# A change to a kernel

A Trainium2 kernel in Tile. Each change is traced through the code before it is run; then its result is given, and at the end why.

## The inputs

From the reference program:

~~~python
D_MODEL = 1024
BATCH = 1
SEQ = 1024
DEPTH = 2
N_META = 16
MIX_WIDTH = D_MODEL
DIFF_WIDTH = MIX_WIDTH // 2
FOX_WIDTH = MIX_WIDTH - DIFF_WIDTH
DIFF_QK_DIM = 64
DIFF_V_DIM = 2 * DIFF_QK_DIM
DIFF_HEADS = DIFF_WIDTH // DIFF_V_DIM
FOX_HEAD_DIM = 64
FOX_HEADS = FOX_WIDTH // FOX_HEAD_DIM
ROPE_THETA = 10000.0
Q_BLOCK = 128
NORM_EPS = 1e-6
SPLITS = (DIFF_HEADS * 2 * DIFF_QK_DIM, DIFF_HEADS * 2 * DIFF_QK_DIM, DIFF_WIDTH, DIFF_WIDTH,
          FOX_WIDTH, FOX_WIDTH, FOX_WIDTH, FOX_WIDTH, FOX_HEADS)
PROJ_WIDTH = sum(SPLITS)
kernel_name = 'hymba_diff_fox_hybrid'
_drawn_inputs = setup_inputs
def setup_inputs(seed: int = 0) -> dict:
    key = jax.random.key(seed)
    ks = jax.random.split(key, 14)
    f32 = jnp.float32
    x = jax.random.normal(ks[0], (BATCH, SEQ, D_MODEL), f32)
    meta_tokens = jax.random.normal(ks[1], (N_META, D_MODEL), f32)
    norm_g = 1.0 + 0.02 * jax.random.normal(ks[2], (DEPTH, D_MODEL), f32)
    w_in = jax.random.normal(ks[3], (DEPTH, D_MODEL, PROJ_WIDTH), f32) * D_MODEL ** -0.5
    b_forget = (jnp.linspace(1.0, 6.0, FOX_HEADS, dtype=f32)[None, :]
                + 0.1 * jax.random.normal(ks[4], (DEPTH, FOX_HEADS), f32))
    lam_q1 = 0.1 * jax.random.normal(ks[5], (DEPTH, DIFF_QK_DIM), f32)
    lam_k1 = 0.1 * jax.random.normal(ks[6], (DEPTH, DIFF_QK_DIM), f32)
    lam_q2 = 0.1 * jax.random.normal(ks[7], (DEPTH, DIFF_QK_DIM), f32)
    lam_k2 = 0.1 * jax.random.normal(ks[8], (DEPTH, DIFF_QK_DIM), f32)
    subln_g = 1.0 + 0.02 * jax.random.normal(ks[9], (DEPTH, DIFF_WIDTH), f32)
    w_out = jax.random.normal(ks[10], (DEPTH, MIX_WIDTH, D_MODEL), f32) * MIX_WIDTH ** -0.5
    final_g = 1.0 + 0.02 * jax.random.normal(ks[11], (D_MODEL,), f32)
    return {'x': x, 'meta_tokens': meta_tokens, 'norm_g': norm_g, 'w_in': w_in,
            'b_forget': b_forget, 'lam_q1': lam_q1, 'lam_k1': lam_k1, 'lam_q2': lam_q2,
            'lam_k2': lam_k2, 'subln_g': subln_g, 'w_out': w_out, 'final_g': final_g}
def setup_inputs(seed=0):
    import zlib
    import numpy as np
    out = dict(_drawn_inputs(seed))
    spreads = {}
    factors = {'norm_g': 2.963, 'subln_g': 6.469, 'final_g': 2.827}
    for name, (base, spread) in spreads.items():
        noise = np.random.default_rng([zlib.crc32(name.encode()), seed]).standard_normal(out[name].shape)
        drawn = base * np.exp(spread * noise) if base else spread * noise
        out[name] = __import__('jax').numpy.asarray(drawn.astype(out[name].dtype))
    for name, factor in factors.items():
        out[name] = (out[name] * factor).astype(out[name].dtype)
    return out
~~~

## The kernel

This version passes the check below. Lines that stand in the diff are not repeated here, as marked.

~~~python
import math
from contextlib import ExitStack
import numpy as np
import concourse.bass as bass
import concourse.tile as tile
from concourse import mybir
from concourse.masks import make_identity
from concourse.mybir import AxisListType as AX
from concourse._compat import with_exitstack
F32 = mybir.dt.float32
F32R = mybir.dt.float32r
BF16 = mybir.dt.bfloat16
I32 = mybir.dt.int32
AF = mybir.ActivationFunctionType
ALU = mybir.AluOpType
P = 128
NM = 16
SEQ = 1024
L = NM + SEQ
D = 1024
KT = D // P
NB = SEQ // P
# ... lines 23 to 30 stand in the diff
def hybrid_kernel(ctx: ExitStack, tc: tile.TileContext, x, meta, norm_g, w_in, b_forget,
                  lam_q1, lam_k1, lam_q2, lam_k2, subln_g, w_out, final_g, cos_t, sin_t, out):
    nc = tc.nc
    PS = bass.MemoryType.PSUM
    x2 = x[0]
    out2 = out[0]
# ... lines 37 to 43 stand in the diff
    dr = ctx.enter_context(tc.tile_pool(name="dr", bufs=1, space=bass.MemoryType.DRAM))
    ps_j = ctx.enter_context(tc.tile_pool(name="ps_j", bufs=2, space=PS))
    ps_s = ctx.enter_context(tc.tile_pool(name="ps_s", bufs=3, space=PS))
    ps_t = ctx.enter_context(tc.tile_pool(name="ps_t", bufs=2, space=PS))
    ps_o = ctx.enter_context(tc.tile_pool(name="ps_o", bufs=1, space=PS))
    def f32(ap):
        return ap.bitcast(F32) if ap.dtype == F32R else ap
    def dma(dst, src):
        nc.sync.dma_start(out=f32(dst), in_=f32(src))
    def pj(nm="pj"):
        return ps_j.tile([P, 512], F32, name=nm, tag="pj")
    def pss():
        return ps_s.tile([P, 512], F32, name="pss")
    def pt():
        return ps_t.tile([P, 512], F32, name="pt")
    def po():
        return ps_o.tile([P, 512], F32, name="po")
    def st(name):
        return big.tile([P, L], F32, name=name, tag="st", bufs=ST)
    def et(name):
        return big.tile([P, L], F32, name=name, tag="e", bufs=4)
    def q2t(name, dt=F32R):
        return big.tile([P, L], dt, name=name, tag="q2", bufs=2)
    ident = const.tile([P, P], F32, name="ident")
    make_identity(nc, ident)
    identb = const.tile([P, P], BF16, name="identb")
    make_identity(nc, identb)
    mask = const.tile([P, P], BF16, name="mask")
    nc.gpsimd.memset(mask, 0.0)
    nc.gpsimd.affine_select(out=mask, in_=mask, compare_op=ALU.is_ge, fill=NEG, base=0,
                            pattern=[[-1, P]], channel_multiplier=1)
    ones = const.tile([P, P], F32, name="ones")
    nc.vector.memset(ones, 1.0)
    epst = const.tile([P, 1], F32, name="epst")
    nc.vector.memset(epst, EPS)
    rawm_d = const.tile([P, 96], F32, name="rawm_d")
    nc.vector.memset(rawm_d, 0.0)
    nlam = const.tile([P, DEPTH], F32, name="nlam")
    gsc = const.tile([P, DEPTH, 4], F32, name="gsc")
    bft = const.tile([8, DEPTH], F32, name="bft")
    dma(bft, b_forget.rearrange("l h -> h l"))
    dma(gsc, subln_g.rearrange("l (h p) -> p l h", p=P))
    lamv = big.tile([P, 4, DEPTH, 64], F32, name="lamv", tag="st", bufs=ST)
    for i, v in enumerate((lam_q1, lam_k1, lam_q2, lam_k2)):
        dma(lamv[:, i], bcast_rows(v, P))
    lamp = big.tile([P, 2, DEPTH, 64], F32, name="lamp", tag="st", bufs=ST)
    nc.vector.tensor_tensor(out=lamp, in0=lamv[:, 0::2], in1=lamv[:, 1::2], op=ALU.mult)
    lams = const.tile([P, 2, DEPTH], F32, name="lams")
    nc.vector.tensor_reduce(out=lams, in_=lamp, axis=AX.X, op=ALU.add)
    nc.scalar.activation(lams, lams, AF.Exp)
    nc.vector.tensor_tensor(out=nlam, in0=lams[:, 1], in1=lams[:, 0], op=ALU.subtract)
    for l in range(DEPTH):
        li = 0.8 - 0.6 * math.exp(-0.3 * l)
        nc.vector.tensor_scalar(out=nlam[:, l:l + 1], in0=nlam[:, l:l + 1], scalar1=-li, scalar2=None, op0=ALU.add)
        nc.vector.tensor_scalar(out=gsc[:, l], in0=gsc[:, l], scalar1=0.5 * (1.0 - li), scalar2=None, op0=ALU.mult)
    XTh = const.tile([P, KT, L], F32R, name="XTh")
    XTl = const.tile([P, KT, L], F32R, name="XTl")
    h1 = dr.tile([L, D], F32, name="h1")
    ms = [dr.tile([P, L], F32, name=f"ms{j}") for j in range(8)]
    augq = dr.tile([8, 4, L], F32, name="augq")
    augk = dr.tile([8, 4, L], F32, name="augk")
    onesr = big.tile([8, L], F32R, name="onesr", tag="st", bufs=ST)
    nc.vector.tensor_copy(onesr[:, 0:512], ones[0:8, 0:1].broadcast_to([8, 512]))
    nc.vector.tensor_copy(onesr[:, 512:L], ones[0:8, 0:1].broadcast_to([8, L - 512]))
    for r in (0, 1):
        dma(augq[:, r], onesr)
        dma(augk[:, 2 + r], onesr)
    def blk(b):
        return (0, NM) if b == 0 else (NM + P * (b - 1), P)
    def rsqrt(dst, v, n, m, tmp):
        iy = dst[:n, :m].bitcast(I32)
        nc.vector.tensor_scalar(out=iy, in0=v[:n, :m].bitcast(I32), scalar1=1, scalar2=None,
                                op0=ALU.logical_shift_right)
        nc.vector.tensor_scalar(out=iy, in0=iy, scalar1=-1.0, scalar2=1597463007.0, op0=ALU.mult, op1=ALU.add)
        for _ in range(3):
            nc.vector.scalar_tensor_tensor(out=tmp[:n, :m], in0=dst[:n, :m], scalar=-0.5, in1=dst[:n, :m],
                                           op0=ALU.mult, op1=ALU.mult)
            nc.vector.tensor_tensor(out=tmp[:n, :m], in0=tmp[:n, :m], in1=v[:n, :m], op=ALU.mult)
            nc.vector.scalar_tensor_tensor(out=dst[:n, :m], in0=tmp[:n, :m], scalar=1.5, in1=dst[:n, :m],
                                           op0=ALU.add, op1=ALU.mult)
    def rms_rows(hb, n, gb, dst):
        ss = sm.tile([P, 8], F32, name="ss", tag="ss", bufs=4)
        nc.scalar.activation(dst[:n], hb[:n], AF.Square, accum_out=ss[:n, 0:1])
        nc.vector.tensor_scalar(out=ss[:n, 1:2], in0=ss[:n, 0:1], scalar1=1.0 / D, scalar2=EPS,
                                op0=ALU.mult, op1=ALU.add)
        rsqrt(ss[:, 2:3], ss[:, 1:2], n, 1, ss[:, 3:4])
        nc.vector.scalar_tensor_tensor(out=dst[:n], in0=hb[:n], scalar=ss[:n, 2:3], in1=gb[:n],
                                       op0=ALU.mult, op1=ALU.mult)
    def build_u(b, hb, gb):
        t0, n = blk(b)
        u = st("u")
        rms_rows(hb, n, gb, u[:, :D])
        for a in range(2):
            ps = pt()
            psv = ps[:, :4 * n].rearrange("p (k t) -> p k t", k=4)
            for k in range(4):
                nc.tensor.transpose(psv[:, k], u[:n, (4 * a + k) * P:(4 * a + k + 1) * P], ident[:n, :n])
            hv = XTh[:, 4 * a:4 * a + 4, t0:t0 + n]
            nc.scalar.copy(hv, psv)
            nc.vector.tensor_tensor(out=XTl[:, 4 * a:4 * a + 4, t0:t0 + n], in0=psv,
                                    in1=hv.bitcast(F32), op=ALU.subtract)
# ... lines 145 to 186 stand in the diff
            A.append(a)
            B.append(b)
        xl = st("xl")
        e = st("fe")
        for t0, n in CH_ALL:
            ps = pj()
# ... lines 193 to 199 stand in the diff
            nc.vector.scalar_tensor_tensor(out=xl[0:8, t0:t0 + n], in0=ps[0:8, :n], scalar=bft[:, l:l + 1],
                                           in1=e[0:8, t0:t0 + n], op0=ALU.add, op1=ALU.add)
            yield 16 * n / 2370.0
        X, E = xl[0:8], e[0:8]
        t = st("ft")[0:8]
        ln = st("fln")[0:8]
        nc.scalar.activation(E, X, AF.Abs)
        nc.scalar.activation(E, E, AF.Exp, scale=-1.0)
        nc.vector.tensor_scalar(out=t, in0=E, scalar1=1.0, scalar2=None, op0=ALU.add)
        nc.scalar.activation(ln, t, AF.Ln)
        nc.vector.tensor_scalar(out=t, in0=t, scalar1=-1.0, scalar2=None, op0=ALU.add)
        nc.vector.tensor_tensor(out=E, in0=E, in1=t, op=ALU.subtract)
        nc.scalar.activation(t, ln, AF.Exp, scale=-1.0)
        nc.vector.tensor_tensor(out=E, in0=E, in1=t, op=ALU.mult)
        nc.vector.tensor_tensor(out=E, in0=E, in1=ln, op=ALU.add)
        nc.vector.scalar_tensor_tensor(out=X, in0=X, scalar=0.0, in1=E, op0=ALU.min, op1=ALU.subtract)
        nc.vector.memset(t, 1.0)
        nc.vector.tensor_tensor_scan(out=ln, data0=t, data1=X, initial=0.0, op0=ALU.mult, op1=ALU.add)
        ch = st("ch")[0:8].bitcast(F32R)
        cl = st("cl")[0:8].bitcast(F32R)
        nc.vector.tensor_copy(ch, ln)
        nc.vector.tensor_tensor(out=cl, in0=ln, in1=ch.bitcast(F32), op=ALU.subtract)
        dma(augq[:, 2], ch)
        dma(augq[:, 3], cl)
        nh = st("nh")[0:8].bitcast(F32R)
        nl = st("nl")[0:8].bitcast(F32R)
        nc.vector.tensor_scalar(out=nh, in0=ch.bitcast(F32), scalar1=-1.0, scalar2=None, op0=ALU.mult)
        nc.vector.tensor_scalar(out=nl, in0=cl.bitcast(F32), scalar1=-1.0, scalar2=None, op0=ALU.mult)
        dma(augk[:, 0], nh)
        dma(augk[:, 1], nl)
        yield 0.0
    class Unit:
        pass
    def unit_cols(j):
        base = (128 * j) if j < 4 else (2048 + 128 * (j - 4))
        return base, base + 512, base + 1024, base + 1536
    def unit_proj(l, j, U, tabs):
        diff = j < 4
        cq, ck, cv, _ = unit_cols(j)
        tq = 0 if l == 0 else NM
        ch_q = CH_ALL if l == 0 else CH_REAL
        U.diff, U.j, U.l, U.tq = diff, j, l, tq
        lowhalf, tophalf = slice(0, 64), slice(64, 128)
        halves = (lowhalf, tophalf)
        def project(col, chunks, t_lo, scale, split):
            if not diff:
                def ev(ps, t0, n):
                    split(ps, 0, scale, t0, n)
                yield from proj(l, col, chunks, ev)
                return
            raw = st("raw")
            def ev(ps, t0, n):
                nc.scalar.activation(raw[:, t0:t0 + n], ps[:, :n], AF.Copy, scale=scale)
            yield from proj(l, col, chunks, ev)
            sw = st("sw")
            for a, b in ((0, 32), (32, 0), (64, 96), (96, 64)):
                dma(sw[a:a + 32, t_lo:], raw[b:b + 32, t_lo:])
            nc.vector.tensor_tensor(out=raw[:, t_lo:], in0=raw[:, t_lo:], in1=tabs[0][:, t_lo:], op=ALU.mult)
            nc.gpsimd.tensor_tensor(out=sw[:, t_lo:], in0=sw[:, t_lo:], in1=tabs[1][:, t_lo:], op=ALU.mult)
            nc.vector.tensor_tensor(out=raw[:, t_lo:], in0=raw[:, t_lo:], in1=sw[:, t_lo:], op=ALU.add)
            split(raw, t_lo, 1.0, t_lo, L - t_lo)
        def sub(dst, src, scale, hi):
            if scale == 1.0:
                nc.vector.tensor_tensor(out=dst, in0=src, in1=hi.bitcast(F32), op=ALU.subtract)
            else:
                nc.vector.scalar_tensor_tensor(out=dst, in0=src, scalar=scale, in1=hi.bitcast(F32),
                                               op0=ALU.mult, op1=ALU.subtract)
        def hi_part(dst, src, scale):
            if scale == 1.0:
# ... lines 269 to 358 stand in the diff
        if W <= 512:
            chs = [(0, W)]
        elif W <= 1024:
            chs = [(0, W // 2), (W // 2, W // 2)]
        else:
# ... lines 364 to 378 stand in the diff
            nc.vector.tensor_reduce(out=s[:, c:c + 1], in_=ps[:, :n], axis=AX.X, op=ALU.max, negate=True)
            pts.append((ps, c0, n))
        nch = len(chs)
        if nch > 1:
            nc.vector.tensor_reduce(out=s[:, 0:1], in_=s[:, 0:nch], axis=AX.X, op=ALU.min)
        for c, (ps, c0, n) in enumerate(pts):
            nc.scalar.activation(E[:, c0:c0 + n], ps[:, :n], AF.Exp, bias=s[:, 0:1], accum_out=s[:, 4 + c:5 + c])
        if nch > 1:
            nc.vector.tensor_reduce(out=s[:, 4:5], in_=s[:, 4:4 + nch], axis=AX.X, op=ALU.add)
        nc.vector.reciprocal(out=s[:, 7:8], in_=s[:, 4:5])
        return E, s[:, 7:8], W
    def probs(U, hd, i):
        if U.diff:
            E1, r1, W = scores(U, 0, i)
            E2, r2, _ = scores(U, 1, i)
            nc.vector.tensor_tensor(out=r2, in0=r2, in1=nlam[:, U.l:U.l + 1], op=ALU.mult)
            nc.gpsimd.tensor_scalar(out=E2[:, :W], in0=E2[:, :W], scalar1=r2, scalar2=1.0, op0=ALU.mult, op1=ALU.mult)
            nc.vector.scalar_tensor_tensor(out=E1[:, :W], in0=E1[:, :W], scalar=r1, in1=E2[:, :W],
                                           op0=ALU.mult, op1=ALU.add)
            return E1
        E, r, W = scores(U, hd, i)
        nc.gpsimd.tensor_scalar(out=E[:, :W], in0=E[:, :W], scalar1=r, scalar2=1.0, op0=ALU.mult, op1=ALU.mult)
        return E
    def finish_o(U, hd, ps, t0, n):
        OT = U.OT
        if U.diff:
            nc.scalar.copy(OT[:, t0:t0 + n], ps[:, :n])
            sq = ptp.tile([P, 256], F32, name="sq", tag="pm")
            nc.scalar.activation(sq[:, :n], ps[:, :n], AF.Square)
            pq = pt()
            nb = (n + P - 1) // P
            for b in range(nb):
                w = min(n, P)
                nc.tensor.matmul(pq[0:w, b:b + 1], lhsT=sq[:, P * b:P * b + w], rhs=ones[:, 0:1], start=True, stop=True)
            c0 = 0 if n < P else 1 + (t0 - NM) // P
            nc.vector.tensor_scalar(out=U.vr[0:w, 0, c0:c0 + nb], in0=pq[0:w, 0:nb], scalar1=1.0 / P, scalar2=EPS,
                                    op0=ALU.mult, op1=ALU.add)
        else:
            a = 64 * hd
            b = 64 - a
            tmp = ptp.tile([P, 256], F32, name="otmp", tag="pm")
            nc.scalar.copy(tmp[a:a + 64, :n], ps[b:b + 64, :n])
            nc.vector.tensor_tensor(out=OT[a:a + 64, t0:t0 + n], in0=ps[a:a + 64, :n], in1=tmp[a:a + 64, :n],
                                    op=ALU.add)
    def split_pt(ps, hi, lo):
        nc.scalar.copy(hi, ps)
        nc.vector.tensor_tensor(out=lo, in0=ps, in1=hi.bitcast(F32), op=ALU.subtract)
    def pv_meta(U, hd, o, pm, n, first, last):
        kk = 96 if U.diff else 64
        nc.tensor.matmul(o[:, :n], lhsT=U.Vm[0:kk, hd, :], rhs=pm[0:kk, :n], start=first, stop=last)
    def split_meta(U, ps, n):
        pm = ptp.tile([96, 256], F32R, name="pm")
        nc.scalar.copy(pm[0:32, :n], ps[0:32, :n])
        b = 32
        if U.diff:
            nc.scalar.copy(pm[32:64, :n], ps[0:32, :n])
            b = 64
        nc.vector.tensor_tensor(out=pm[b:b + 32, :n], in0=ps[0:32, :n], in1=pm[0:32, :n].bitcast(F32),
                                op=ALU.subtract)
        return pm
    def pv(U, hd, o, kb, hi, lo, last):
        if U.diff:
            nc.tensor.matmul(o[:, :256], lhsT=U.V[:, kb, 0, :], rhs=hi, start=False, stop=False)
            nc.tensor.matmul(o[:, :256], lhsT=U.V[:, kb, 1, :], rhs=hi, start=False, stop=False)
            nc.tensor.matmul(o[:, :256], lhsT=U.V[:, kb, 0, :], rhs=lo, start=False, stop=last)
        else:
            nc.tensor.matmul(o[:, :256], lhsT=U.V[:, kb, hd, :], rhs=hi, start=False, stop=False)
            nc.tensor.matmul(o[:, :256], lhsT=U.V[:, kb, hd, :], rhs=lo, start=False, stop=last)
# ... lines 447 to 459 stand in the diff
        for m in range(2):
            nc.scalar.activation(pm2[:, m, 0:16], sv[:, m], AF.Exp, bias=s[0:16, m:m + 1],
                                 accum_out=s[0:16, 2 + m:3 + m])
        nc.vector.reciprocal(out=s[0:16, 4:6], in_=s[0:16, 2:4])
        if U.diff:
            nc.vector.tensor_tensor(out=s[0:16, 5:6], in0=s[0:16, 5:6], in1=nlam[0:16, U.l:U.l + 1], op=ALU.mult)
        for m in range(2):
            nc.vector.tensor_scalar(out=pm2[:, m, 0:16], in0=pm2[:, m, 0:16], scalar1=s[0:16, 4 + m:5 + m],
                                    scalar2=None, op0=ALU.mult)
        if U.diff:
            nc.vector.tensor_tensor(out=pm2[:, 0, 0:16], in0=pm2[:, 0, 0:16], in1=pm2[:, 1, 0:16], op=ALU.add)
        for hd in range(1 if U.diff else 2):
            ps = pt()
            nc.tensor.transpose(ps[0:32, 0:16], pm2[:, hd], ident[0:16, 0:16])
            pm = split_meta(U, ps, 16)
            o = po()
            pv_meta(U, hd, o, pm, 16, True, True)
            finish_o(U, hd, o, 0, 16)
    def attend(U, park):
        U.OT = big.tile([P, L], F32, name="OT", tag="ot", bufs=2)
        if U.diff:
            U.vr = sm.tile([P, 3, 12], F32, name="vr_", tag="subn", bufs=2)
        if U.l == 0:
            attend_meta(U)
            yield 1.0
        nh = 1 if U.diff else 2
        for c in range(4):
            for hd in range(nh):
                P0 = probs(U, hd, 2 * c)
                yield (1 + U.diff) * (NM + P * (2 * c + 1)) * 2 / 2370.0
                P1 = probs(U, hd, 2 * c + 1)
                yield (1 + U.diff) * (NM + P * (2 * c + 2)) * 2 / 2370.0
                o = po()
                ps = pt()
                nc.tensor.transpose(ps[0:32, 0:P], P0[:, 0:32], ident)
                nc.tensor.transpose(ps[0:32, P:2 * P], P1[:, 0:32], ident)
                pm = split_meta(U, ps, 256)
                pv_meta(U, hd, o, pm, 256, True, False)
                for g in range(c):
                    ps = pt()
                    for a in range(2):
                        k0 = NM + (2 * g + a) * P
                        for b, PP in enumerate((P0, P1)):
                            nc.tensor.transpose(ps[:, (2 * a + b) * P:(2 * a + b + 1) * P], PP[:, k0:k0 + P], ident)
                    hi = ptp.tile([P, 512], F32R, name="pth", bufs=3)
                    lo = ptp.tile([P, 512], F32R, name="ptl", bufs=2)
                    split_pt(ps, hi, lo)
                    for a in range(2):
                        sl = slice(256 * a, 256 * a + 256)
                        pv(U, hd, o, 2 * g + a, hi[:, sl], lo[:, sl], False)
                    yield 1.2
                ps = pt()
                k0 = NM + 2 * c * P
                nc.tensor.transpose(ps[:, 0:P], P0[:, k0:k0 + P], ident)
                nc.tensor.transpose(ps[:, P:2 * P], P1[:, k0:k0 + P], ident)
                nc.tensor.transpose(ps[:, 2 * P:3 * P], P1[:, k0 + P:k0 + 2 * P], ident)
                hi = ptp.tile([P, 512], F32R, name="pth", bufs=3)
                lo = ptp.tile([P, 512], F32R, name="ptl", bufs=2)
                nc.gpsimd.memset(hi[:, 0:P].bitcast(F32), 0.0)
                nc.gpsimd.memset(lo[:, 0:P].bitcast(F32), 0.0)
                split_pt(ps[:, 0:3 * P], hi[:, P:4 * P], lo[:, P:4 * P])
                pv(U, hd, o, 2 * c, hi[:, P:3 * P], lo[:, P:3 * P], False)
                hv = hi.rearrange("p (a t) -> p a t", t=P)[:, 0::3, :]
                lv = lo.rearrange("p (a t) -> p a t", t=P)[:, 0::3, :]
                pv(U, hd, o, 2 * c + 1, hv, lv, True)
                finish_o(U, hd, o, NM + 256 * c, 256)
                yield 1.2
        tq = U.tq
        OT = U.OT
        if U.diff:
            if U.l == 0:
                rsqrt(U.vr[:, 1], U.vr[:, 0], NM, 1, U.vr[:, 2])
            rsqrt(U.vr[:, 1, 1:9], U.vr[:, 0, 1:9], P, 8, U.vr[:, 2, 1:9])
            dg = et("dg")
            if U.l == 0:
                nc.vector.memset(dg[:, 0:NM], 0.0)
                nc.vector.tensor_scalar(out=dg[0:NM, 0:NM], in0=ident[0:NM, 0:NM], scalar1=U.vr[0:NM, 1, 0:1],
                                        scalar2=None, op0=ALU.mult)
            for b in range(NB):
                nc.vector.tensor_scalar(out=dg[:, NM + P * b:NM + P * b + P], in0=ident,
                                        scalar1=U.vr[:, 1, 1 + b:2 + b], scalar2=None, op0=ALU.mult)
            for t0, n in (CH_ALL if U.l == 0 else CH_REAL):
                ps = pt()
                nc.tensor.matmul(ps[:, :n], lhsT=ones, rhs=dg[:, t0:t0 + n], start=True, stop=True)
                nc.vector.scalar_tensor_tensor(out=OT[:, t0:t0 + n], in0=OT[:, t0:t0 + n],
                                               scalar=gsc[:, U.l, U.j:U.j + 1],
                                               in1=ps[:, :n], op0=ALU.mult, op1=ALU.mult)
                yield 0.5
        if park:
            dma(ms[U.j][:, tq:], OT[:, tq:])
    def drain(g):
        for _ in g:
            pass
    def weave(ga, gb, ta, tb):
        a = b = 0.0
        da = db = False
        while not (da and db):
            if not da and (db or a / ta <= b / tb):
                try:
                    a += next(ga)
                except StopIteration:
                    da = True
            else:
                try:
                    b += next(gb)
                except StopIteration:
                    db = True
    gb = st("gb")[:, :D]
    dma(gb, bcast_rows(norm_g[0], P))
    for b in range(NB + 1):
        t0, n = blk(b)
        hb = et("hb")[:, :D]
        dma(hb[:n], meta if b == 0 else x2[P * (b - 1):P * b])
        build_u(b, hb, gb)
    for l in range(DEPTH):
        tabs = (q2t("cos", F32), q2t("sin", F32))
        dma(tabs[0], cos_t)
        dma(tabs[1], sin_t)
        units = [Unit() for _ in range(8)]
        drain(unit_proj(l, 0, units[0], tabs))
        drain(forget(l))
        for j in range(8):
            if j < 7:
                drain(attend(units[j], j >= 4))
                drain(unit_proj(l, j + 1, units[j + 1], tabs))
                if j < 4:
                    drain(unit_gate(l, units[j], False))
            else:
                drain(attend(units[j], False))
                for jj in range(4, 8):
                    drain(unit_gate(l, units[jj], jj < 7))
        tq = 0 if l == 0 else NM
        for j in range(8):
            mt = st("mt")
            dma(mt[:, tq:], ms[j][:, tq:])
# ... lines 595 to 602 stand in the diff
            raw = st("wor")
            dma(raw[:, :D], w_out[l, P * k:P * k + P, :])
            pair = []
# ... lines 606 to 612 stand in the diff
        gb = st("gb")[:, :D]
        dma(gb, bcast_rows(norm_g[l + 1] if l + 1 < DEPTH else final_g, P))
        blocks = list(range(NB + 1)) if l == 0 else list(range(1, NB + 1))
        for b in blocks:
            t0, n = blk(b)
            hb = st("hb")[:, :D]
            if l == 0:
                dma(hb[:n], meta if b == 0 else x2[P * (b - 1):P * b])
            else:
                dma(hb[:n], h1[t0:t0 + n])
            m0 = t0
            for hf in range(2):
                ps = pj() if hf == 0 else pss()
                cnt = 0
                for k in range(KT):
                    for w, xx in ((0, XTh), (1, XTh), (0, XTl)):
                        nc.tensor.matmul(ps, lhsT=xx[:, k, m0:m0 + P], rhs=wo[k][w][:, 512 * hf:512 * hf + 512],
                                         start=(cnt == 0), stop=(cnt == 23))
                        cnt += 1
                nc.vector.tensor_tensor(out=hb[:n, 512 * hf:512 * hf + 512], in0=ps[:n],
                                        in1=hb[:n, 512 * hf:512 * hf + 512], op=ALU.add)
            if l == 0:
                if b > 0:
                    dma(h1[t0:t0 + n], hb[:n])
                build_u(b, hb, gb)
            else:
                o = st("fo")[:, :D]
                rms_rows(hb, n, gb, o)
                dma(out2[P * (b - 1):P * b], o)
_INS = ['x', 'meta_tokens', 'norm_g', 'w_in', 'b_forget', 'lam_q1', 'lam_k1', 'lam_q2', 'lam_k2',
        'subln_g', 'w_out', 'final_g']
_OUTS = [((1, SEQ, D), 'float32')]
def rope_tables():
    half = 32
    inv = (np.float32(10000.0) ** (-np.arange(half, dtype=np.float32) / np.float32(half))).astype(np.float32)
    ang = (np.arange(L, dtype=np.float32)[:, None] * inv[None, :]).astype(np.float32).astype(np.float64)
    cos = np.cos(ang).astype(np.float32).T
    sin = np.sin(ang).astype(np.float32).T
    return (np.ascontiguousarray(np.concatenate([cos, cos, cos, cos])),
            np.ascontiguousarray(np.concatenate([-sin, sin, -sin, sin])))
def kernel(**inputs):
    import concourse.bacc as _bacc
    from concourse.bass_utils import run_bass_kernel_spmd as _run
    nc = _bacc.Bacc("TRN2", target_bir_lowering=False, num_devices=1)
    arrays, args = {}, []
    named = [(n, np.ascontiguousarray(inputs[n])) for n in _INS]
    cos, sin = rope_tables()
    named += [("rope_cos", cos), ("rope_sin", sin)]
    for name, a in named:
        arrays[f"in_{name}_dram"] = a
        args.append(nc.dram_tensor(f"in_{name}_dram", a.shape, mybir.dt.from_np(a.dtype), kind="ExternalInput").ap())
    for i, (shape, dtype) in enumerate(_OUTS):
        dt = mybir.dt.from_np(np.dtype(dtype))
        args.append(nc.dram_tensor(f"out_{i}_dram", shape, dt, kind="ExternalOutput").ap())
    with tile.TileContext(nc) as tc:
        hybrid_kernel(tc, *args)
    r = _run(nc, [arrays], core_ids=[0])
    return r.results[0]["out_0_dram"]
~~~

## The check

Each version is built for the chip and then run in the instruction-level simulator with its race detector on. The run must end, and the outputs must be finite and agree with the reference within bounds. A version can fail by a data race, a semaphore race, a deadlock, NaN or inf, wrong values, a read of memory that it has not written, or a refusal by the build. The simulator fills memory that was never written with NaN and refuses most reads of bytes that still belong to an earlier tile. Tile gives a tile its slot at its first write; tiles of one tag take their slots in the order in which the code first writes them, while other ready work may be reordered; a deadlock over slots is found when the kernel is built.

## Change 1, to the kernel above

~~~diff
--- before.py
+++ after.py
@@ -23,8 +23,7 @@
 NEG = -1.0e30
 EPS = 1e-6
 DEPTH = 2
-WR = 2
-ST = 5
+ST = 4
 def bcast_rows(ap, n):
     return bass.AP(tensor=ap.tensor, offset=ap.offset, ap=[[0, n]] + list(ap.ap))
 @with_exitstack
@@ -37,7 +36,7 @@
     const = ctx.enter_context(tc.tile_pool(name="const", bufs=1))
     wp = ctx.enter_context(tc.tile_pool(name="wp", bufs=3))
     vp = ctx.enter_context(tc.tile_pool(name="vp", bufs=2))
-    stk = ctx.enter_context(tc.tile_pool(name="stk", bufs=3))
+    stk = ctx.enter_context(tc.tile_pool(name="stk", bufs=2))
     big = ctx.enter_context(tc.tile_pool(name="big", bufs=4))
     ptp = ctx.enter_context(tc.tile_pool(name="ptp", bufs=2))
     sm = ctx.enter_context(tc.tile_pool(name="sm", bufs=6))
@@ -145,42 +144,43 @@
     def load_w(l, col):
         his, los = [], []
         for hf in range(2):
-            raw = wp.tile([P, 4, P], F32, name="wraw", tag="wraw", bufs=WR)
-            dma(raw, w_in[l, 512 * hf:512 * hf + 512, col:col + P].rearrange(
-                "(k p) c -> p k c", p=P))
-            hi = wp.tile([P, 4, P], F32R, name="whi", tag="whi")
-            nc.gpsimd.tensor_scalar(out=hi, in0=raw, scalar1=1.0, scalar2=1.0, op0=ALU.mult, op1=ALU.mult)
-            lo = wp.tile([P, 4, P], F32R, name="wlo", tag="wlo")
-            nc.gpsimd.tensor_tensor(out=lo, in0=raw, in1=hi.bitcast(F32), op=ALU.subtract)
-            his.append(hi)
-            los.append(lo)
+            raw = wp.tile([P, 4, P], F32, name="wraw", tag="wraw", bufs=2)
+            dma(raw, w_in[l, 512 * hf:512 * hf + 512, col:col + P].rearrange("(k p) c -> p k c", p=P))
+            for qt in range(2):
+                r = raw[:, 2 * qt:2 * qt + 2]
+                hi = wp.tile([P, 2, P], F32R, name="whi", tag="whi", bufs=6)
+                nc.gpsimd.tensor_scalar(out=hi, in0=r, scalar1=1.0, scalar2=1.0, op0=ALU.mult, op1=ALU.mult)
+                lo = wp.tile([P, 2, P], F32R, name="wlo", tag="wlo", bufs=6)
+                nc.gpsimd.tensor_tensor(out=lo, in0=r, in1=hi.bitcast(F32), op=ALU.subtract)
+                his.append(hi)
+                los.append(lo)
         return his, los
     CH_ALL = [(0, 348), (348, 346), (694, 346)]
     CH_REAL = [(NM, 512), (NM + 512, 512)]
+    CH_BLK = [(0, NM + 2 * P), (NM + 2 * P, 3 * P), (NM + 5 * P, 3 * P)]
     def proj(l, col, chunks, evac):
         his, los = load_w(l, col)
         for t0, n in chunks:
             ps = pj(f"pj_{l}_{col}")
             cnt = 0
-            for hf in range(2):
-                for k in range(4):
-                    kk = 4 * hf + k
-                    for w, xx in ((his[hf], XTh), (los[hf], XTh), (his[hf], XTl)):
-                        nc.tensor.matmul(ps[:, :n], lhsT=w[:, k, :], rhs=xx[:, kk, t0:t0 + n],
-                                         start=(cnt == 0), stop=(cnt == 23))
-                        cnt += 1
+            for k in range(KT):
+                hi, lo = his[k // 2][:, k % 2, :], los[k // 2][:, k % 2, :]
+                for w, xx in ((hi, XTh), (lo, XTh), (hi, XTl)):
+                    nc.tensor.matmul(ps[:, :n], lhsT=w, rhs=xx[:, k, t0:t0 + n],
+                                     start=(cnt == 0), stop=(cnt == 23))
+                    cnt += 1
             evac(ps, t0, n)
             yield 24 * n / 2370.0
     def forget(l):
-        raw = wp.tile([P, KT, 8], F32, name="wf", tag="wraw", bufs=WR)
+        raw = wp.tile([P, KT, 8], F32, name="wf", tag="wraw", bufs=2)
         dma(raw, w_in[l, :, 4096:4104].rearrange("(k p) c -> p k c", p=P))
         A, B = [], []
-        for hf in range(2):
-            a = wp.tile([P, 4, P], F32R, name="wfa", tag="whi")
-            b = wp.tile([P, 4, P], F32R, name="wfb", tag="wlo")
+        for qt in range(4):
+            a = wp.tile([P, 2, P], F32R, name="wfa", tag="whi", bufs=6)
+            b = wp.tile([P, 2, P], F32R, name="wfb", tag="wlo", bufs=6)
             nc.gpsimd.memset(a.bitcast(F32), 0.0)
             nc.gpsimd.memset(b.bitcast(F32), 0.0)
-            r = raw[:, 4 * hf:4 * hf + 4]
+            r = raw[:, 2 * qt:2 * qt + 2]
             nc.vector.tensor_copy(a[:, :, 0:8], r)
             nc.vector.tensor_tensor(out=a[:, :, 32:40], in0=r, in1=a[:, :, 0:8].bitcast(F32), op=ALU.subtract)
             nc.vector.tensor_copy(b[:, :, 32:40], r)
@@ -193,7 +193,7 @@
             cnt = 0
             for kk in range(KT):
                 for w, xx in ((A, XTh), (B, XTl)):
-                    nc.tensor.matmul(ps[:, :n], lhsT=w[kk // 4][:, kk % 4, :], rhs=xx[:, kk, t0:t0 + n],
+                    nc.tensor.matmul(ps[:, :n], lhsT=w[kk // 2][:, kk % 2, :], rhs=xx[:, kk, t0:t0 + n],
                                      start=(cnt == 0), stop=(cnt == 15))
                     cnt += 1
             nc.scalar.copy(e[0:8, t0:t0 + n], ps[32:40, :n])
@@ -269,90 +269,95 @@
                 nc.scalar.copy(dst, src)
             else:
                 nc.scalar.activation(dst, src, AF.Copy, scale=scale)
-        U.Ka = [stk.tile([P, L], F32R, name="ka") for _ in range(2)]
-        U.Kb = [stk.tile([P, L], F32R, name="kb") for _ in range(2)]
+        U.K1 = [stk.tile([P, L], F32R, name=f"k{m}") for m in range(2)]
         def split_k(src, c0, scale, t0, n):
             for m in range(2):
-                s = halves[m]
-                x = src[s, c0:c0 + n]
-                hi = U.Ka[m][s, t0:t0 + n]
+                x = src[halves[m], c0:c0 + n]
+                hi = U.K1[m][halves[m], t0:t0 + n]
                 hi_part(hi, x, scale)
-                d = s if diff else lowhalf
-                sub(U.Kb[m][d, t0:t0 + n], x, scale, hi)
+                sub(U.K1[m][halves[1 - m], t0:t0 + n], x, scale, hi)
         yield from project(ck, CH_ALL, 0, 1.0, split_k)
-        for m in range(2):
-            dma(U.Ka[m][halves[1 - m]], U.Ka[m][halves[m]])
-            if diff:
-                dma(U.Kb[m][halves[1 - m]], U.Kb[m][halves[m]])
-            else:
-                dma(U.Kb[m][64:68], augk[2 * (j - 4) + m])
-        U.Q1 = [stk.tile([P, L], F32R, name="q1") for _ in range(2)]
+        U.Qa = [stk.tile([P, L], F32R, name=f"qa{m}") for m in range(2)]
+        if diff:
+            ql = stk.tile([P, L], F32R, name="ql", tag="ql")
+            U.Qb = [ql[halves[m]] for m in range(2)]
+            U.Kb = [U.K1[m][halves[m]] for m in range(2)]
+            lo_at = halves
+        else:
+            k2 = [stk.tile([P, L], F32R, name="k2a", tag="ql"), q2t("k2b")]
+            q2 = [st("q2").bitcast(F32R) for m in range(2)]
+            for m in range(2):
+                dma(k2[m][0:64], U.K1[m][halves[m]])
+                dma(k2[m][64:68], augk[2 * (j - 4) + m])
+                dma(q2[m][64:68, tq:], augq[2 * (j - 4) + m, :, tq:])
+            U.Qb = [q2[m][0:68] for m in range(2)]
+            U.Kb = [k2[m][0:68] for m in range(2)]
+            lo_at = (lowhalf, lowhalf)
         def split_q(src, c0, scale, t0, n):
             for m in range(2):
                 x = src[halves[m], c0:c0 + n]
-                hi = U.Q1[m][halves[m], t0:t0 + n]
+                hi = U.Qa[m][halves[m], t0:t0 + n]
                 hi_part(hi, x, scale)
-                sub(U.Q1[m][halves[1 - m], t0:t0 + n], x, scale, hi)
+                sub((ql if diff else q2[m])[lo_at[m], t0:t0 + n], x, scale, hi)
         yield from project(cq, ch_q, tq, 0.125, split_q)
-        if diff:
-            U.Q2 = U.Q1
-        else:
-            U.Q2 = [q2t("q2") for _ in range(2)]
-            for m in range(2):
-                dma(U.Q2[m][0:64, tq:], U.Q1[m][halves[m], tq:])
-                dma(U.Q2[m][64:68, tq:], augq[2 * (j - 4) + m, :, tq:])
-        vr = st("vr")
-        def evv(ps, t0, n):
-            nc.scalar.activation(vr[:, t0:t0 + n], ps[:, :n], AF.Copy, scale=1.0 if diff else 0.5)
-        yield from proj(l, cv, CH_ALL, evv)
+        for m in range(2):
+            dma(U.Qa[m][halves[1 - m], tq:], U.Qa[m][halves[m], tq:])
         V = vp.tile([P, NB, 2, P], F32R, name="V")
         V4 = V.rearrange("p b a (c d) -> p b (a c) d", d=64)
-        for g in range(2):
+        Vm = vp.tile([96, 2, P], F32R, name="Vm")
+        def evv(ps, t0, n):
+            vr = big.tile([P, 512], F32, name="vr", tag="ck", bufs=2)
+            nc.scalar.activation(vr[:, :n], ps[:, :n], AF.Copy, scale=1.0 if diff else 0.5)
+            tok = t0
+            if t0 == 0:
+                rm3 = rawm_d.rearrange("p (r c) -> p r c", r=3)
+                for r in ((0, 1, 2) if diff else (0, 1)):
+                    nc.vector.tensor_copy(rm3[:, r, 0:NM], vr[:, 0:NM])
+                ps = pj("vt")
+                nc.tensor.transpose(ps[0:96, 0:P], rawm_d, ident)
+                if diff:
+                    nc.scalar.copy(Vm[:, 0, :], ps[0:96, 0:P])
+                    nc.vector.tensor_tensor(out=Vm[32:64, 0, :], in0=ps[32:64, 0:P],
+                                            in1=Vm[32:64, 0, :].bitcast(F32), op=ALU.subtract)
+                else:
+                    Vm4 = Vm.rearrange("p a (c d) -> p (a c) d", d=64)
+                    src = ps[0:96, 0:P].rearrange("p (m d) -> p m d", m=2)
+                    nc.scalar.copy(Vm4[:, 0::3, :], src)
+                    nc.vector.tensor_tensor(out=Vm4[:, 1:3, :], in0=src, in1=Vm4[:, 0::3, :].bitcast(F32),
+                                            op=ALU.subtract)
+                tok = NM
+            b0 = (tok - NM) // P
+            nb = (t0 + n - tok) // P
             ps = pj("vt")
-            psv = ps.rearrange("p (b d) -> p b d", b=4)
-            for b in range(4):
-                t0 = NM + (4 * g + b) * P
-                nc.tensor.transpose(psv[:, b], vr[:, t0:t0 + P], ident)
+            for b in range(nb):
+                o = tok + b * P - t0
+                nc.tensor.transpose(ps[:, b * P:(b + 1) * P], vr[:, o:o + P], ident)
             if diff:
-                hv, lv, src = V[:, 4 * g:4 * g + 4, 0, :], V[:, 4 * g:4 * g + 4, 1, :], psv
+                hv, lv = V[:, b0:b0 + nb, 0, :], V[:, b0:b0 + nb, 1, :]
+                src = ps[:, :nb * P].rearrange("p (b d) -> p b d", d=P)
             else:
-                hv, lv = V4[:, 4 * g:4 * g + 4, 0::3, :], V4[:, 4 * g:4 * g + 4, 1:3, :]
-                src = ps.rearrange("p (b m d) -> p b m d", b=4, m=2)
+                hv, lv = V4[:, b0:b0 + nb, 0::3, :], V4[:, b0:b0 + nb, 1:3, :]
+                src = ps[:, :nb * P].rearrange("p (b m d) -> p b m d", m=2, d=64)
             nc.scalar.copy(hv, src)
             nc.vector.tensor_tensor(out=lv, in0=src, in1=hv.bitcast(F32), op=ALU.subtract)
-        rawm = rawm_d
-        rm3 = rawm.rearrange("p (r c) -> p r c", r=3)
-        for r in ((0, 1, 2) if diff else (0, 1)):
-            nc.vector.tensor_copy(rm3[:, r, 0:NM], vr[:, 0:NM])
-        ps = pj("vt")
-        nc.tensor.transpose(ps[0:96, 0:P], rawm, ident)
-        Vm = vp.tile([96, 2, P], F32R, name="Vm")
-        if diff:
-            nc.scalar.copy(Vm[:, 0, :], ps[0:96, 0:P])
-            nc.vector.tensor_tensor(out=Vm[32:64, 0, :], in0=ps[32:64, 0:P], in1=Vm[32:64, 0, :].bitcast(F32),
-                                    op=ALU.subtract)
-        else:
-            Vm4 = Vm.rearrange("p a (c d) -> p (a c) d", d=64)
-            src = ps[0:96, 0:P].rearrange("p (m d) -> p m d", m=2)
-            nc.scalar.copy(Vm4[:, 0::3, :], src)
-            nc.vector.tensor_tensor(out=Vm4[:, 1:3, :], in0=src, in1=Vm4[:, 0::3, :].bitcast(F32), op=ALU.subtract)
+        yield from proj(l, cv, CH_BLK, evv)
         U.V, U.Vm = V, Vm
     def unit_gate(l, U, from_dram):
         tq = U.tq
         cz = unit_cols(U.j)[3]
-        gate = big.tile([P, L], F32, name="gate", tag="gate", bufs=1)
-        def evz(ps, t0, n):
-            nc.scalar.activation(gate[:, t0:t0 + n], ps[:, :n], AF.Tanh, scale=0.5)
-            nc.vector.scalar_tensor_tensor(out=gate[:, t0:t0 + n], in0=gate[:, t0:t0 + n], scalar=1.0,
-                                           in1=ps[:, :n], op0=ALU.add, op1=ALU.mult)
-        yield from proj(l, cz, CH_ALL if l == 0 else CH_REAL, evz)
         if from_dram:
-            OT = st("otl")
+            OT = big.tile([P, L], F32, name="otl", tag="ot", bufs=2)
             dma(OT[:, tq:], ms[U.j][:, tq:])
         else:
             OT = U.OT
-        nc.vector.tensor_tensor(out=gate[:, tq:], in0=OT[:, tq:], in1=gate[:, tq:], op=ALU.mult)
-        dma(ms[U.j][:, tq:], gate[:, tq:])
+        def evz(ps, t0, n):
+            gt = big.tile([P, 512], F32, name="gt", tag="ck", bufs=2)
+            nc.scalar.activation(gt[:, :n], ps[:, :n], AF.Tanh, scale=0.5)
+            nc.vector.scalar_tensor_tensor(out=gt[:, :n], in0=gt[:, :n], scalar=1.0,
+                                           in1=ps[:, :n], op0=ALU.add, op1=ALU.mult)
+            nc.vector.tensor_tensor(out=OT[:, t0:t0 + n], in0=OT[:, t0:t0 + n], in1=gt[:, :n], op=ALU.mult)
+        yield from proj(l, cz, CH_ALL if l == 0 else CH_REAL, evz)
+        dma(ms[U.j][:, tq:], OT[:, tq:])
     def scores(U, m, i):
         t = NM + P * i
         W = NM + P * (i + 1)
@@ -364,15 +369,14 @@
             chs = [(0, 348), (348, 346), (694, 346)]
         s = sm.tile([P, 8], F32, name="sst", tag="sst", bufs=8)
         E = et("E")
-        kq = P if U.diff else 68
         pts = []
         for c, (c0, n) in enumerate(chs):
             ps = pss()
             nn = max(n, 256)
-            nc.tensor.matmul(ps[:, :nn], lhsT=U.Q1[m][:, t:t + P], rhs=U.Ka[m][:, c0:c0 + nn],
+            nc.tensor.matmul(ps[:, :nn], lhsT=U.Qa[m][:, t:t + P], rhs=U.K1[m][:, c0:c0 + nn],
                              start=True, stop=False)
             last = c == len(chs) - 1
-            nc.tensor.matmul(ps[:, :nn], lhsT=U.Q2[m][0:kq, t:t + P], rhs=U.Kb[m][0:kq, c0:c0 + nn],
+            nc.tensor.matmul(ps[:, :nn], lhsT=U.Qb[m][:, t:t + P], rhs=U.Kb[m][:, c0:c0 + nn],
                              start=False, stop=not last)
             if last:
                 nc.tensor.matmul(ps[:, n - P:n], lhsT=identb, rhs=mask, start=False, stop=True)
@@ -447,13 +451,12 @@
     def attend_meta(U):
         ps = pss()
         s = sm.tile([P, 8], F32, name="sst", tag="sst", bufs=8)
-        kq = P if U.diff else 68
         pm2 = sm.tile([16, 2, 32], F32, name="pm2", tag="pm2", bufs=2)
         nc.vector.memset(pm2, 0.0)
         for m in range(2):
             r = ps[:, 16 * m:16 * m + 16]
-            nc.tensor.matmul(r, lhsT=U.Q1[m][:, 0:P], rhs=U.Ka[m][:, 0:NM], start=True, stop=False)
-            nc.tensor.matmul(r, lhsT=U.Q2[m][0:kq, 0:P], rhs=U.Kb[m][0:kq, 0:NM], start=False, stop=False)
+            nc.tensor.matmul(r, lhsT=U.Qa[m][:, 0:P], rhs=U.K1[m][:, 0:NM], start=True, stop=False)
+            nc.tensor.matmul(r, lhsT=U.Qb[m][:, 0:P], rhs=U.Kb[m][:, 0:NM], start=False, stop=False)
             nc.tensor.matmul(r, lhsT=identb, rhs=mask[:, 0:NM], start=False, stop=True)
         sv = ps[0:16, 0:32].rearrange("p (m k) -> p m k", m=2)
         nc.vector.tensor_reduce(out=s[0:16, 0:2], in_=sv, axis=AX.X, op=ALU.max, negate=True)
@@ -595,8 +598,8 @@
             nc.scalar.copy(XTh[:, j, tq:], mt[:, tq:])
             nc.vector.tensor_tensor(out=XTl[:, j, tq:], in0=mt[:, tq:], in1=XTh[:, j, tq:].bitcast(F32),
                                     op=ALU.subtract)
-        slots = [("q1", stk)] * 3 + [("ka", stk)] * 3 + [("kb", stk)] * 3 + [("e", big)] * 4 + [("q2", big)] * 2 + [("gate", big)]
-        nb_ = {"q1": 3, "ka": 3, "kb": 3, "e": 4, "q2": 2, "gate": 1}
+        slots = [(t, stk) for t in ("k0", "k1", "qa0", "qa1", "ql") for _ in range(2)] + [("q2", big)] * 2 + [("e", big)] * 4
+        nb_ = {"e": 4}
         wo = []
         si = 0
         for k in range(KT):
@@ -606,7 +609,7 @@
             for _ in range(2):
                 tg, pl = slots[si]
                 si += 1
-                pair.append(pl.tile([P, L], F32R, name=f"wo_{tg}", tag=tg, bufs=nb_[tg]))
+                pair.append(pl.tile([P, L], F32R, name=f"wo_{tg}", tag=tg, bufs=nb_.get(tg, 2)))
             nc.scalar.copy(pair[0][:, :D], raw[:, :D])
             nc.gpsimd.tensor_tensor(out=pair[1][:, :D], in0=raw[:, :D], in1=pair[0][:, :D].bitcast(F32), op=ALU.subtract)
             wo.append(pair)
~~~

### Trace

1. Hunks.
- `ST` 5→4 (tag `st`); `WR` inlined as 2.
- `stk` bufs 3→2.
- `load_w`, `proj`, `forget`: weight tiles become `[P,2,P]`, tags `whi`/`wlo` with bufs 6, index `k // 2`, `k % 2`; `CH_BLK` added.
- `unit_proj`: `K1` (tags k0, k1) holds hi/lo; `Qa` (qa0, qa1) holds hi twice; `ql` (tag ql); fox units get `k2` (ql, q2) and `q2` (two `st` tiles); V is split per chunk through `vr` (tag ck) and `pj("vt")`.
- `unit_gate`: `otl` moves to tag `ot`, `gt` uses tag ck, `OT` is gated in place.
- `scores`, `attend_meta`: new operands.
- `slots` for `wo` are renamed.

2. Weight tiles. One `load_w` holds 4 `whi` and 4 `wlo` tiles, and `forget` holds 4 + 4. Both fit in 6 slots. For k=0, 5, 7 the operand is `his[0][:,0]`, `his[2][:,1]`, `his[3][:,1]`. These are rows hf·4+qt·2+i = 0, 5, 7, so the contraction index agrees.

3. Tag `st` in `forget` with four slots: is a fifth tile needed while four are live? First writes go `fe`, `xl`, `ft`, `fln`, which fills all four. `ch` is written by `tensor_copy(ch, ln)` and needs a release. `xl`, `ft` and `fe` are last read at or before the scan, so three slots free up. `ch` and `cl` take two, with `fln` still live. `nh` takes the third, and `nl` takes the slot of `fln`, released after the subtract into `cl`. No cycle forms.

4. Tag `st` elsewhere. Diff `project` holds `raw` and `sw`, two tiles. Fox units hold two `q2` tiles through `attend`, which allocates nothing under `st`. The next unit's two `q2` tiles use the other two slots. The output stage holds `gb`, `hb`, `u` or `fo`, three at least. The preamble holds `lamv`, `lamp`, `onesr`, which release once their own readers finish. Four slots are enough.

5. Tag `q2` (2 slots). `tabs` takes both at the layer start and is last read in `unit_proj(l,3)`. Unit 4's `k2b` comes later in program order and feeds nothing that unit 3's rope needs. Units 4 to 7 then use one slot each. The `wo` pair follows the last `attend`. The next layer's `tabs` waits for the `wo` matmuls, which do not depend on it.

6. Tag `ql` and the k/qa tags (2 slots). Each unit allocates one tile per tag, dead after its `attend`. Unit j+2's first write waits on `attend(j)`, earlier in program order.

7. Tag `ot` (2 slots) now shared with `otl`: can unit 7's `OT` starve the gates? Units 0 to 3 hold `OT` until `unit_gate(j)`, which precedes `attend(j+1)`. Units 4 to 6 release after the park `dma(ms[U.j][:, tq:], OT[:, tq:])`. OT7 holds one slot until the last gate. `otl` for 4, 5, 6 rotate through the other slot, each released by its own store to `ms`. The allocator draws from a free pool, so `otl5` takes the slot `otl4` left rather than OT7's. Gate 5's weight loads do not block the release: with `otl5`'s load queued on sync after the store of `otl4`, the order is that of the program. No deadlock follows.

8. PSUM tag `pj` (2 banks) inside `evv`. Chunk 0: projection tile A is live, and `activation(vr[:, :n], ps[:, :n])` is its only reader. The meta `vt` tile takes bank B. The second `vt` takes A once the copy ends. The parameter `ps` is rebound only after that read. Chunk 1's projection tile waits for B, released by the `Vm` writes. Each wait points backwards in program order.

9. `CH_BLK` = (0,272), (272,384), (656,384), ending at 1040, each n ≤ 512.
- Chunk 0: tok=16, b0=0, nb=256/128=2, o=16, 144; reads end at 272.
- Chunk 1: b0=2, nb=3, o=0, 128, 256.
- Chunk 2: b0=5, nb=3.
Blocks 0 to 7 of `V` are all written, and `src` covers only the `nb * P` written columns. The `Vm` code runs once, after `vr[:, 0:NM]` exists. In fox units block 2 of `rawm_d` keeps data from unit 3, written under the same name, and `pv_meta` reads only `0:64`.

10. Score arithmetic. `K1[m]` has hi in `halves[m]` and lo in the other half. `Qa[m]` has q-hi in both halves after the DMA. The first matmul gives qh·kh + qh·kl. In diff units the second is `ql[halves[m]]` against `K1[m][halves[m]]`, which is ql·kh over 64 rows. The old form also carried ql·kl, a product of two residuals and negligible. In fox units `q2[m][0:64]` is q-lo and `k2[m][0:64]` is k-hi. Rows 64:68 pair augq (1,1,ch,cl) with augk (nh,nl,1,1), which gives c_q − c_k.

11. Legality of the diff second matmul. For m=1 both `lhsT` and `rhs` start at partition 64, with K=64. The Trainium skill, "TensorE: Matmul & The Clock Gate", requires the row tile position to match the operands' start partition at 0/32/64/96, and 64 qualifies for both. Could row tiles collide in one bank? The Trainium skill, "PSUM — Partial Sum Buffer", says two writes from different row tiles of one tiling mode into one bank × quadrant collide. In `scores` each 64-row matmul sits between full 128-row matmuls, and m=0 and m=1 use separate `pss()` tiles. In `attend_meta` one bank receives the row-0 tile (m=0) and the row-64 tile (m=1). Between them stand the m=0 mask matmul and the m=1 `Qa` matmul, both 128 rows wide and sharing array rows with each tile. Matmuls start and complete in program order, so these two separate the tiles. This is the thinnest margin in the change.

12. Partition starts in `sub`. For `split_k` with diff and m=0, inputs `raw[0:64]` and `hi` at 0:64 share a start, and only the output moves to 64:128. For m=1 both start at 64. In fox units `x` is in PSUM, with one SBUF input. Two SBUF inputs never start in different quadrants.

13. Unwritten reads. At l=1, `Qa`, `ql` and `q2` are written from column 16, and `scores` reads `t:t+P` with t ≥ 16. `attend_meta` runs only at l=0, where tq=0. `K1` and `k2` are written over all of L, covering `nn` = 256 at i=0. `q2` rows 0:68 are all written: DMA for 64:68, `sub` for 0:64. The tile `st("q2").bitcast(F32R)` is written and read under the same name. `evz` touches `OT[:, t0:t0+n]` from tq, as written by `finish_o` or the reload. `augq` rows 2 and 3 come from `forget(l)`, before unit 4.

14. `wo` slots: 10 + 2 + 4 = 16 tiles for 8 pairs, with bufs 2 and 4 equal to each tag's size. All 16 can be live together, and at this stage nothing else allocates these tags.

15. Space in 4160-byte tiles. `stk` goes 9→10, `st` 5→4, `gate` 1→0, net −4160 B. `ck` adds 2×2048 B. `whi`/`wlo` stay at 6144 B each. The total falls by 64 B, so the build has room.

16. Weighing. No slot cycle, unwritten read or index error was found, and the arithmetic loses only ql·kl. The riskiest new access is the 64-row matmul at partition 64 sharing a bank in `attend_meta`. The mask matmul `lhsT=identb, rhs=mask[:, 0:NM]` and the following full-row matmul close it. The version is forecast to pass.

Verdict before the run: it passes the check (chance of passing: 72 in 100).

### Result

The version failed with a data race.

~~~text
PsumBankConflict: PSUM bank conflict (core 0): PE WRITE(pss_918) and the earlier PE WRITE(pss_918) both use PSUM bank 2, partitions 0-31, and nothing orders them: the earlier instruction is PE instruction #347 and engine PE is only synchronized with PE instructions through #313. PSUM collision: two Tensor Engine matmuls from different row tiles (stationary operands at SBUF partitions 0 and 64, tiling mode 64x128) write the same PSUM bank quadrant (partitions 0-127 and 0-127) without ordering. The PE array runs different row tiles of one tiling mode concurrently; on trn2 this is NRT error 1004 (PSUM_COLLISION) at 4 or more fp32 columns per matmul and silently wrong sums at 1-2 columns.
Prior Instruction I-923 :  PE Matmult out=[dt.float32@pss_918_set:[[512, 128], [1, 16]]] in=[dt.float32r@k0_445_set:[[1040, 64], [1, 16]], dt.float32r@ql_560_set:[[1040, 64], [1, 128]]] start_tensor_calc=False stop_tensor_calc=False tile_size=(64, 128) tile_position=(0, 0) 
Current Instruction I-926 :  PE Matmult out=[dt.float32@pss_918_set+16:[[512, 128], [1, 16]]] in=[dt.float32r@k1_446_set+66560:[[1040, 64], [1, 16]], dt.float32r@ql_560_set+66560:[[1040, 64], [1, 128]]] start_tensor_calc=False stop_tensor_calc=False tile_size=(64, 128) tile_position=(64, 0) 
~~~

## Trying a fix

The message sets I-923 against I-926, two TensorE writes into `pss_918`. I-923 writes columns 0 to 15 from `k0_445`/`ql_560` at partition 0; I-926 writes columns 16 to 31 from `k1_446`/`ql_560` at partition 64. These are the m=0 and m=1 `U.Qb`/`U.Kb` matmuls of `attend_meta`. `U.Qb = [ql[halves[m]] for m in range(2)]`, with its `U.Kb` twin, made them 64-row tiles. Step 11 met this pair but took the two full-row matmuls between them for a separator; program order gives no such wait, since PE is synchronized only through #313 while the earlier write is #347. A repair can keep row tiles 0 and 64 out of one bank. `scores` already gives each m its own `pss()` tile, so `attend_meta` should too, keeping the compact operands.

~~~diff
--- before.py
+++ after.py
@@ -450,17 +450,18 @@
             nc.tensor.matmul(o[:, :256], lhsT=U.V[:, kb, hd, :], rhs=lo, start=False, stop=last)
     def attend_meta(U):
-        ps = pss()
+        sv = []
         s = sm.tile([P, 8], F32, name="sst", tag="sst", bufs=8)
         pm2 = sm.tile([16, 2, 32], F32, name="pm2", tag="pm2", bufs=2)
         nc.vector.memset(pm2, 0.0)
         for m in range(2):
-            r = ps[:, 16 * m:16 * m + 16]
+            ps = pss()
+            r = ps[:, 0:NM]
             nc.tensor.matmul(r, lhsT=U.Qa[m][:, 0:P], rhs=U.K1[m][:, 0:NM], start=True, stop=False)
             nc.tensor.matmul(r, lhsT=U.Qb[m][:, 0:P], rhs=U.Kb[m][:, 0:NM], start=False, stop=False)
             nc.tensor.matmul(r, lhsT=identb, rhs=mask[:, 0:NM], start=False, stop=True)
-        sv = ps[0:16, 0:32].rearrange("p (m k) -> p m k", m=2)
-        nc.vector.tensor_reduce(out=s[0:16, 0:2], in_=sv, axis=AX.X, op=ALU.max, negate=True)
+            sv.append(ps[0:16, 0:NM])
+            nc.vector.tensor_reduce(out=s[0:16, m:m + 1], in_=sv[m], axis=AX.X, op=ALU.max, negate=True)
         for m in range(2):
-            nc.scalar.activation(pm2[:, m, 0:16], sv[:, m], AF.Exp, bias=s[0:16, m:m + 1],
+            nc.scalar.activation(pm2[:, m, 0:16], sv[m], AF.Exp, bias=s[0:16, m:m + 1],
                                  accum_out=s[0:16, 2 + m:3 + m])
         nc.vector.reciprocal(out=s[0:16, 4:6], in_=s[0:16, 2:4])
~~~

Each m now writes its own bank, so row tiles 0 and 64 never meet in a live tile; a reused bank is first released by its readers, which waited for the earlier matmuls. Two `pss` tiles are live against three slots, so no slot cycle arises and PSUM use does not grow. The maxima keep their columns of `s`. The remaining risk is a second fault in the parts from layer 0's first `attend_meta` on, which this error hid. Chance of passing: 86 in 100.

The patched version passed the check.

The run confirms that a `pss()` tile for each m removes the conflict and that no second fault was hidden; the patched version was not run on a chip. The patch cures the fault: row tiles 0 and 64 no longer write one live bank. It gives up the shared bank and the single `tensor_reduce` over both maps, and keeps the compact operands. No other printed place needs the same mend.

## Why change 1 failed

The Trainium skill, "PSUM — Partial Sum Buffer", gives the deciding rule: different row tiles of one tiling mode must not write one bank × quadrant at the same time, and software has to order them. Disjoint columns do not help. The passing kernel shared `ps` as well, but `kq = P if U.diff else 68` started every operand at partition 0, so no second row tile existed.

If the two writes overlap on a chip, 16 columns raise error 1004. Whether they overlap there with two full-height matmuls between them was not run, so harm is unclear.

The trace in hindsight. Step 11 found the pair and closed it wrongly: "Matmuls start and complete in program order, so these two separate the tiles." It took in-order start and completion to mean that one matmul has finished writing before a later one begins. The tensor engine page it cited states that order for tiles that run concurrently, starting about 4 ns apart. The PSUM page it cited leaves synchronisation of row tiles to software.

Reading the code alone could have shown it: one `ps = pss()` stands above the `m` loop, with nothing between the two 64-row matmuls except other matmuls. Step 16 repeated the error: the mask matmul "and the following full-row matmul close it". The counts in steps 9, 14 and 15 hold on a recount.

To carry over. When a change shortens matmul operands so that they fall in different row tiles, as at partitions 0 and 64 here, look for a PSUM bank and quadrant that both tiles write. Other matmuls queued between the two do not count as ordering: give each row tile its own PSUM tile, or make the later write wait on a semaphore for the earlier one to complete.
